# A change to a kernel

A Trainium2 kernel in raw Bass. Each change is traced through the code before it is run; then its result is given, and at the end why.

## The inputs

From the reference program:

~~~python
D_MODEL = 1024
BATCH = 1
SEQ = 256
DEPTH = 2
DEC_BATCH = 8
DEC_SEQ = 1
PAST_LEN = 2048
PAGE_SIZE = 128
D_MIX = D_MODEL
C_CONV = 3 * D_MIX // 8
C_POOL = D_MIX // 4
C_ATT = D_MIX - C_CONV - C_POOL
HEAD_DIM = 64
N_HEADS = C_ATT // HEAD_DIM
CONV_W = 31
POOL_WINDOWS = (2, 4, 8, 16)
N_POOL_GROUPS = 4
POOL_GC = C_POOL // N_POOL_GROUPS
POOL_BUF = 15
DILATIONS = (1, 4, 16)
KEYS_PER_PATTERN = 128
N_PAT = 3
SEG = KEYS_PER_PATTERN + 1
MAX_WINDOW = 2048
ROPE_THETA = 10000.0
EPS = 1e-6
Q_BLOCK = 64
D_IN = 3 * C_CONV + 2 * C_POOL + 4 * C_ATT
kernel_name = "hymba_conv_pool_dilated_decoder_step"
_drawn_inputs = setup_inputs
def setup_inputs(seed: int = 0) -> dict:
    key = jax.random.key(seed)
    ks = jax.random.split(key, 20)
    f32 = jnp.float32
    win_buf = min(MAX_WINDOW, PAST_LEN)
    n = lambda i, shape, s: s * jax.random.normal(ks[i], shape, f32)
    return {
        "x_prompt": n(0, (BATCH, SEQ, D_MODEL), 1.0),
        "x_sample": n(1, (DEC_BATCH, DEC_SEQ, D_MODEL), 1.0),
        "state_conv": n(2, (DEPTH, DEC_BATCH, CONV_W - 1, C_CONV), 0.5),
        "state_pool": n(3, (DEPTH, DEC_BATCH, POOL_BUF, C_POOL), 0.6),
        "cache_k_win": n(4, (DEPTH, DEC_BATCH, win_buf, N_HEADS, HEAD_DIM), 1.0),
        "cache_v_win": n(5, (DEPTH, DEC_BATCH, win_buf, N_HEADS, HEAD_DIM), 0.6),
        "norm_g": 1.0 + n(6, (DEPTH, D_MODEL), 0.05),
        "w_in": n(7, (DEPTH, D_MODEL, D_IN), D_MODEL ** -0.5),
        "conv_w": n(8, (DEPTH, CONV_W, C_CONV), CONV_W ** -0.5),
        "conv_b": n(9, (DEPTH, C_CONV), 0.02),
        "ln_g": 1.0 + n(10, (DEPTH, C_CONV), 0.05),
        "ln_b": n(11, (DEPTH, C_CONV), 0.02),
        "pool_w": n(12, (DEPTH, N_POOL_GROUPS, POOL_GC, POOL_GC), POOL_GC ** -0.5),
        "pool_scale": 1.0 + n(13, (DEPTH, C_POOL), 0.1),
        "q_norm_g": 1.0 + n(14, (DEPTH, HEAD_DIM), 0.05),
        "k_norm_g": 1.0 + n(15, (DEPTH, HEAD_DIM), 0.05),
        "w_out": n(16, (DEPTH, D_MIX, D_MODEL), 0.5 * D_MIX ** -0.5),
    }
def setup_inputs(seed=0):
    import zlib
    import numpy as np
    out = dict(_drawn_inputs(seed))
    spreads = {}
    factors = {'conv_b': 8.0, 'ln_g': 6.088, 'ln_b': 8.0, 'pool_scale': 3.163, 'q_norm_g': 21.592}
    for name, (base, spread) in spreads.items():
        noise = np.random.default_rng([zlib.crc32(name.encode()), seed]).standard_normal(out[name].shape)
        drawn = base * np.exp(spread * noise) if base else spread * noise
        out[name] = __import__('jax').numpy.asarray(drawn.astype(out[name].dtype))
    for name, factor in factors.items():
        out[name] = (out[name] * factor).astype(out[name].dtype)
    return out
~~~

## The kernel

This version passes the check below. Parts that the changes do not touch are left out, as marked.

~~~python
from contextlib import ExitStack
import numpy as np
import concourse.bass as bass
from concourse import mybir
F32 = mybir.dt.float32
ALU = mybir.AluOpType
ACT = mybir.ActivationFunctionType
AX = mybir.AxisListType
P = 128
DEPTH, D_MODEL, SEQ, NS, PAST = 2, 1024, 256, 8, 2048
C_CONV, C_POOL, C_ATT, HD = 384, 256, 384, 64
NH = C_ATT // HD
CONV_W, POOL_BUF, POOL_WINDOWS = 31, 15, (2, 4, 8, 16)
DILATIONS, KEYS = (1, 4, 16), 128
EPS = 1e-6
D_IN = 3 * C_CONV + 2 * C_POOL + 4 * C_ATT
T = SEQ + NS
KD = D_MODEL // P
CT, PT_, AT = C_CONV // P, C_POOL // P, C_ATT // P
TAIL = CONV_W - 1
PER_S = P // NS
PAIRS = NS // 2
SAMPLE_ORDER = [s + PAIRS * e for s in range(PAIRS) for e in range(2)]
SCALE = float(HD) ** -0.5
MASKED = -1e30
GATHER = []
# ... lines 27 to 31 left out
SLOTS = sum(g[2] for g in GATHER)
NEW = SLOTS
SCORE_CUTS = [(a, a + 4) for a in range(0, SLOTS, 4)]
COL = {}
_c = 0
for _n, _w in (("a_val", C_CONV), ("a_glu", C_CONV), ("a_gate", C_CONV), ("b_val", C_POOL), ("b_gate", C_POOL),
               ("q", C_ATT), ("k", C_ATT), ("v", C_ATT), ("c_gate", C_ATT)):
    COL[_n] = _c
    _c += _w
ROW_CW = 0
ROW_PS = CONV_W * CT
HALVED = ROW_PS + PT_
ROW_CB = HALVED
ROW_LG = ROW_CB + CT
ROW_LB = ROW_LG + CT
ROW_NG = ROW_LB + CT
ROW_QN = ROW_NG + KD
ROW_KN = ROW_QN + 1
ROWS = ROW_KN + 1
PROJ = []
# ... lines 52 to 54 left out
PROJ += [("q", t, "w1", t * P) for t in range(AT)]
PROJ += [("k", t, "w1", C_ATT + t * P) for t in range(AT)]
PROJ += [("v", t, "w1", 2 * C_ATT + t * P) for t in range(AT)]
PROJ += [("c_gate", t, "w0", 2 * C_POOL + t * P) for t in range(AT)]
PROJ += [("b_val", t, "w0", t * P) for t in range(PT_)]
PROJ += [("b_gate", t, "w0", C_POOL + t * P) for t in range(PT_)]
NPROJ = len(PROJ)
PIDX = {(g, t): n for n, (g, t, _, _) in enumerate(PROJ)}
GATES = [(g, t) for g, t, _, _ in PROJ if g in ("a_glu", "a_gate", "c_gate", "b_gate")]
GATE_USED = {"a_glu": "u_ok", "c_gate": "sig_c_ok", "a_gate": "sig_a_ok", "b_gate": "sig_b_ok"}
NGATES = len(GATES)
TANH_SET, LOG_SET = "exp_and_others", "natural_log_exp_and_others"
RING = 3
NRING = NPROJ + KD
assert NRING % RING == 0
CONV_TAPS = CONV_W * CT
# ... lines 71 to 73 left out
SV_CUTS = [(0, 8), (8, 16), (16, SLOTS + 1)]
# ... lines 75 to 87 left out
}
def taps_of(counts, done):
    left, out = list(counts), []
    while sum(left):
        t = max(range(CT), key=lambda i: (left[i] > 0, not (out and out[-1][1] == i), left[i]))
        out.append((done[t], t))
        done[t] += 1
        left[t] -= 1
    return out
SCHEDULE = ["par", "rms"]
TAPS = []
_done = [0] * CT
for _n in range(NPROJ):
    SCHEDULE.append(("proj", _n))
    _steps = list(_behind.get(_n, []))
    if PROJ[_n][0] in ("a_glu", "a_gate", "c_gate", "b_gate"):
        _at = [i for i, _s in enumerate(_steps) if _s[0] == "score"]
        _steps.insert(_at[0] + 1 if _at else 0, ("gate", _n))
    SCHEDULE += _steps
    if _n in _taps:
        _new = taps_of(_taps[_n], _done)
        SCHEDULE.append(("conv", len(TAPS), len(TAPS) + len(_new)))
        TAPS += _new
assert _done == [CONV_W] * CT, _done
SCHEDULE += [("wout", m) for m in range(KD)]
TR = {}
for _s in SCHEDULE:
    if _s in ("par", "st0", "st1", "qb", "kb", "vb", "conv_p", "conv_s", "pool_ps", "spT") or \
            (isinstance(_s, tuple) and _s[0] in ("vtok", "ktok", "probT")):
        TR[_s] = len(TR)
NTR = len(TR)
ST = {}
for _s in SCHEDULE:
    if _s in ("rms", "ln1", "ln2") or (isinstance(_s, tuple) and _s[0] == "norm"):
        ST[_s] = len(ST)
NST = len(ST)
NRT = 2 * AT + PT_
TABLE_BEFORE = {("proj", 0): TANH_SET, ("norm", 0): LOG_SET, ("proj", PIDX[("c_gate", 0)]): TANH_SET,
                "ln2": LOG_SET, ("proj", PIDX[("b_gate", 0)]): TANH_SET, ("wout", 0): LOG_SET}
assert set(TABLE_BEFORE) <= set(SCHEDULE)
ACT_SCHEDULE = [_s for _s in SCHEDULE if _s != "ln2"]
ACT_SCHEDULE.insert(ACT_SCHEDULE.index(("proj", PIDX[("b_gate", 0)])), "ln2")
HALF_ROWS, PIECE_ROWS = 1008, 3
HALVES = [(kind, s, h) for kind in ("k", "v") for s in range(NS) for h in range(2)]
BULK_DMAS = DEPTH * len(HALVES) + 2
XROUNDS = 5
def sample_rows(s):
    first = 2 * PER_S * (s // 2) + s % 2
    return slice(first, first + 2 * PER_S - 1, 2)
def multiplicity(off):
    return sum((off >= 0) & (off % d == 0) & (off <= d * KEYS) for d in DILATIONS)
def constants():
    f = np.float32
    half = HD // 2
    inv = np.power(f(10000.0), -np.arange(half, dtype=f) / f(half)).astype(f)
    pos = np.concatenate([np.arange(SEQ), np.full(NS, PAST)]).astype(f)
    ang = (pos[None, :] * inv[:, None]).astype(f)
    part = np.arange(P)
    cos, sin = np.cos(ang)[part % half].astype(f), np.sin(ang)[part % half].astype(f)
    ident = np.eye(P, dtype=f)
    heads = (part[:, None] // HD == part[None, :] // HD).astype(f)
    rot = np.zeros((P, P), f)
    for m in range(P):
        rot[m + half if m % HD < half else m - half, m] = -1.0 if m % HD < half else 1.0
    def log_of(c):
        return np.where(c > 0, np.log(np.maximum(c, 1)), MASKED).astype(f)
    i, j = part[:, None], np.arange(SEQ)[None, :]
    bias = np.concatenate([log_of(multiplicity(i - j[:, :P])), log_of(multiplicity(P + i - j))], axis=1)
    sample, a = 2 * (part // (2 * PER_S)) + part % 2, part[:, None] % (2 * PER_S) // 2
# ... lines 157 to 171 left out
    return at, np.ascontiguousarray(np.concatenate(list(parts.values()), axis=1))
def trunk_program(nc, ins, const, const_at, outs):
    (y_prompt, y_sample, o_conv_p, o_pool_p, o_k_p, o_v_p, o_conv_s, o_pool_s, o_k_s, o_v_s) = outs
    with ExitStack() as ctx:
        def sb(name, shape):
            return ctx.enter_context(nc.sbuf_tensor(name, shape, F32))
        def bank(name):
            return ctx.enter_context(nc.psum_tensor(name, [P, 512], F32))
        def sem(name):
            return ctx.enter_context(nc.semaphore(name))
        cst = sb("cst", [P, const.shape[1]])
        C = {name: cst[:, a:b] for name, (a, b) in const_at.items()}
        ones = sb("ones", [P, P])
        w0 = sb("w0", [P, KD, 3 * C_CONV])
        w1 = sb("w1", [P, KD, 3 * C_ATT])
        wbuf = {"w0": w0, "w1": w1}
        kv = sb("kv", [P, SLOTS, C_ATT])
        x_tok = kv[:, :, :].rearrange("p a b -> p (a b)")
        xT = sb("xT", [P, KD, T])
# ... lines 191 to 206 left out
        vT = sb("vT", [P, AT, T])
        v_tok = sb("v_tok", [P, 2, C_ATT])
        k_tok = sb("k_tok", [P, 2, C_ATT])
        qb = sb("qb", [P, C_ATT])
        kvb = sb("kvb", [P, 2, C_ATT])
        rep = sb("rep", [P, AT, P])
        prod = flat[:, 0:C_ATT]
        ssc = sb("ssc", [P, SLOTS + 1, NH])
        spr = sb("spr", [P, SLOTS + 1, NH])
        spm = sb("spm", [P, (SLOTS + 1) * NH, NS])
        spsum = sb("spsum", [P, NH * NS])
        srl = sb("srl", [NH * NS, 1])
        so = sb("so", [P, C_ATT])
        mx = sb("mx", [P, 4, 32])
        mx2 = sb("mx2", [P, 2])
# ... lines 222 to 244 left out
        ps = bank("ps")
        prt = bank("prt")
        psc = bank("psc")
        ptr = bank("ptr")
        po = bank("po")
        per = {}
        S = {}
        for name, n in dict(
                par_in=10 * 16, st_in=2 * 16, pw_in=4 * 16, q_in=16, v_w_in=16, b_in=16, c_in=16,
                a_val_in=16, a_gate_in=16, a_in=16, wo_in=16, k_in=3 * NS * 16, v_in=3 * NS * 16,
                v_out=16, k_out=16, new_out=4 * 16, tail_out=4 * 16, state_out=2 * 16,
                pj_full=NRING, pj_free0=NRING // RING, pj_free1=NRING // RING, pj_free2=NRING // RING,
                tr_full=NTR, tr_free=NTR, st_full=NST, st_free=NST, rt_full=NRT, rt_free=NRT,
                sc_full=NH + 1, sc_free=NH + 1, o_full=NH, o_free=AT,
                xsq=KD, r_h_ok=1, h_ok=KD, qk_raw=2 * AT, qk_r=2 * AT, qk_ok=2 * AT,
                v_raw=AT, rep_ok=3, sig_ok=NGATES, u_ok=CT, sig_c_ok=AT, sig_a_ok=CT, sig_b_ok=PT_,
                nmax_ok=NH, p_raw=NH, p_ok=NH, kprod_ok=len(SCORE_CUTS), ks_used=len(SCORE_CUTS), ssub=1, sexp=1, spm_ok=1, so_ok=1,
                conv_ok=CONV_TAPS, yc_ok=1,
                ysq=1, rstd_ok=1, z_ok=1, ztanh=1, b_val_ok=PT_, pd_ok=1,
                mix_a=1, mix_b=PT_, mix_c=AT, mix_s=1, xT_ok=KD).items():
            S[name] = sem(name)
            per[name] = n
        early_in, const_in, x_in = sem("early_in"), sem("const_in"), sem("x_in")
        squared, diagonal_ok = sem("squared"), sem("diagonal_ok")
        bulk_out, y_out = sem("bulk_out"), sem("y_out")
        zeroed, x_turned, x_copied = sem("zeroed"), sem("x_turned"), sem("x_copied")
        y_turned, y_copied = sem("y_turned"), sem("y_copied")
        dve_done = sem("dve_done")
        block = ctx.enter_context(nc.Block())
        START = ("pj_free0", "pj_free1", "pj_free2", "tr_free", "rt_free", "sc_free", "o_free")
        first = {name: 1 for name in START}
        def nth(l, name, n):
            return l * per[name] + n + first.get(name, 0)
        cache = {"k": ins["cache_k_win"], "v": ins["cache_v_win"]}
        @block.sync
        def _(sp):
            def one(name, l):
                return ins[name][bass.ds(l, 1)]
            def gather(kind, l, name, used=None):
                at = 0
                for lo, d, n in GATHER:
                    if used is not None:
                        last = next(i for i, (a, b) in enumerate(SCORE_CUTS) if b >= at + n)
                        sp.wait_ge(S[used], nth(l, used, last + 1))
                    for s in SAMPLE_ORDER:
                        rows = one(f"cache_{kind}_win", l)[:, s, lo:lo + d * n * PER_S]
                        rows = rows.rearrange("o (a b e) h d -> (o a) b e (h d)", a=PER_S, e=d)[:, :, 0, :]
                        sp.dma_start(kv[sample_rows(s), at:at + n, :], rows).then_inc(S[name], 16)
                    at += n
            def weights(l, buf, at, w_name, c0, n, name):
                sp.dma_start(buf[:, :, at:at + n],
                             one(w_name, l)[:, :, c0:c0 + n].rearrange("o (k p) n -> p (o k) n", p=P))\
                    .then_inc(S[name], 16)
            def params(l):
                sp.wait_ge(S["tr_full"], nth(l - 1, "tr_full", TR["par"] + 1))
                for r0, name, pat in ((ROW_CW, "conv_w", "o w (t c) -> (o w t) c"), (ROW_CB, "conv_b", "o (t c) -> (o t) c"),
                                      (ROW_LG, "ln_g", "o (t c) -> (o t) c"), (ROW_LB, "ln_b", "o (t c) -> (o t) c"),
                                      (ROW_PS, "pool_scale", "o (t c) -> (o t) c"), (ROW_NG, "norm_g", "o (t c) -> (o t) c")):
                    src = one(name, l).rearrange(pat, c=P)
                    sp.dma_start(prow[r0:r0 + src.shape[0], :], src).then_inc(S["par_in"], 16)
                for r0, name in ((ROW_QN, "q_norm_g"), (ROW_KN, "k_norm_g")):
                    for h in range(2):
                        sp.dma_start(prow[r0:r0 + 1, h * HD:(h + 1) * HD], one(name, l)).then_inc(S["par_in"], 16)
            def states(l):
                sp.wait_ge(S["tr_full"], nth(l - 1, "tr_full", TR["st1"] + 1))
                sp.dma_start(st_conv[:, :, :], one("state_conv", l).rearrange("o (r s) w c -> (o s w) r c", r=2)
                             ).then_inc(S["st_in"], 16)
                sp.dma_start(st_pool[:, :], one("state_pool", l).rearrange("o s w c -> (o s w) c")).then_inc(S["st_in"], 16)
            early = const_at["eps"][1]
            sp.dma_start(x_tok[:, 0:2 * D_MODEL].rearrange("p (r d) -> p r d", r=2),
                         ins["x_prompt"].rearrange("b (r p) d -> p (b r) d", p=P)).then_inc(x_in, 16)
            sp.dma_start(x_tok[0:NS, 2 * D_MODEL:3 * D_MODEL],
                         ins["x_sample"].rearrange("s t d -> (s t) d")).then_inc(x_in, 16)
            sp.dma_start(cst[:, 0:early], const[:, 0:early]).then_inc(early_in, 16)
            weights(0, w0, 0, "w_in", COL["a_val"], 2 * C_CONV, "a_val_in")
            sp.dma_start(cst[:, early:], const[:, early:]).then_inc(const_in, 16)
            for l in range(DEPTH):
                if l > 0:
                    sp.wait_ge(S["pj_full"], nth(l - 1, "pj_full", NPROJ))
                    weights(l, w0, 0, "w_in", COL["a_val"], 3 * C_CONV, "a_in")
                else:
                    weights(l, w0, 2 * C_CONV, "w_in", COL["a_gate"], C_CONV, "a_gate_in")
                sp.wait_ge(zeroed, 1)
                if l > 0:
                    sp.wait_ge(S["rt_full"], nth(l, "rt_full", 0))
                for g in range(len(POOL_WINDOWS)):
                    r = 64 * (g % 2)
                    sp.dma_start(pw[r:r + 64, g // 2, r:r + 64], one("pool_w", l)[:, g].rearrange("o c d -> (o c) d"))\
                        .then_inc(S["pw_in"], 16)
                sp.wait_ge(x_copied, XROUNDS)
                if l > 0:
                    sp.wait_ge(S["sc_full"], nth(l - 1, "sc_full", NH + 1))
                gather("k", l, "k_in")
                sp.wait_ge(S["pj_full"], nth(l, "pj_full", PIDX[("a_gate", CT - 1)] + 1))
                weights(l, w0, 0, "w_in", COL["b_val"], 2 * C_POOL, "b_in")
                gather("v", l, "v_in", "ks_used")
                for name, out, keep in (("state_conv", o_conv_s, TAIL - 1), ("state_pool", o_pool_s, POOL_BUF - 1)):
                    sp.dma_start(out[bass.ds(l, 1), :, 0:keep].rearrange("o s w c -> (o s) (w c)"),
                                 one(name, l)[:, :, 1:keep + 1].rearrange("o s w c -> (o s) (w c)"))\
                        .then_inc(S["state_out"], 16)
                if l < DEPTH - 1:
                    params(l + 1)
                    states(l + 1)
            for r in range(2):
                sp.wait_ge(y_copied, 2 * r + 2)
                sp.dma_start(y_prompt.rearrange("b (r p) d -> r p (b d)", p=P)[r], x_tok[:, r * D_MODEL:(r + 1) * D_MODEL]).then_inc(y_out, 16)
            sp.wait_ge(y_copied, XROUNDS)
            sp.dma_start(y_sample.rearrange("s t d -> (s t) d"), x_tok[0:NS, 2 * D_MODEL:3 * D_MODEL]).then_inc(y_out, 16)
            sp.wait_ge(bulk_out, 16 * BULK_DMAS)
            for name in ("v_out", "k_out", "new_out", "tail_out", "state_out"):
                sp.wait_ge(S[name], DEPTH * per[name])
            sp.wait_ge(y_out, 48)
        @block.gpsimd
        def _(pool):
            for name in START:
                pool.sem_inc(S[name], 1)
            pool.wait_ge(S["a_gate_in"], 16)
            for l in reversed(range(DEPTH)):
                for kind, s, h in HALVES:
                    cache, out = (ins["cache_k_win"], o_k_s) if kind == "k" else (ins["cache_v_win"], o_v_s)
                    a, b = h * HALF_ROWS, (h + 1) * HALF_ROWS
                    dst = out[l, s, a:b].rearrange("(c e r) h d -> c e (r h d)", c=16, r=PIECE_ROWS)
                    src = cache[l, s, a + 1:b + 1].rearrange("(c e r) h d -> c e (r h d)", c=16, r=PIECE_ROWS)
                    pool.dma_start(dst, src, max_dma_last_dim=PIECE_ROWS * C_ATT * 4).then_inc(bulk_out, 16)
            for cache, out in ((ins["cache_k_win"], o_k_s), (ins["cache_v_win"], o_v_s)):
                pool.dma_start(out.rearrange("l s t h d -> (l s) (t h d)")[:, 2 * HALF_ROWS * C_ATT:(PAST - 1) * C_ATT],
                               cache.rearrange("l s t h d -> (l s) (t h d)")[:, (2 * HALF_ROWS + 1) * C_ATT:]).then_inc(bulk_out, 16)
        @block.tensor
        def _(pe):
            def turn(out, in_, rows):
                return nc.tensor.transpose(out, in_, C["ident"][0:rows, 0:rows])
            pe.wait_ge(early_in, 16)
            pe.wait_ge(x_in, 32)
            for u in range(XROUNDS):
                if u >= 2:
                    pe.wait_ge(x_copied, u - 1)
                out = (psc, po)[u % 2]
                if u < 4:
                    r, k0 = u // 2, 4 * (u % 2)
                    for k in range(4):
                        col = r * D_MODEL + (k0 + k) * P
                        last = turn(out[:, k * P:(k + 1) * P], x_tok[:, col:col + P], P)
                else:
                    for k in range(KD):
                        col = 2 * D_MODEL + k * P
                        last = turn(out[:, k * NS:(k + 1) * NS], x_tok[0:NS, col:col + P], NS)
                last.then_inc(x_turned, 1)
            def sum_squares(k):
                return nc.tensor.matmul(ps[:, 0:T], ones[:, :], hT[:, k, :], start=(k == 0), stop=(k == KD - 1))
            pe.wait_ge(diagonal_ok, 1)
            nc.tensor.matmul(ps[:, 0:P], ones[:, :], diagonal[:, 0:P], start=True, stop=True)
            nc.tensor.matmul(ps[:, P:SEQ], ones[:, :], diagonal[:, P:SEQ], start=True, stop=True)
            nc.tensor.matmul(ps[:, SEQ:T], ones[0:NS, :], diagonal[0:NS, SEQ:T], start=True, stop=True).then_inc(S["st_full"], 1)
            for l in range(DEPTH):
                def tr_use(step):
                    pe.wait_ge(S["tr_free"], nth(l, "tr_free", TR[step]))
                for step in SCHEDULE:
                    kind = step[0] if isinstance(step, tuple) else step
                    if kind == "par":
                        pe.wait_ge(S["par_in"], nth(l, "par_in", per["par_in"]))
# ... lines 405 to 414 left out
                    elif kind == "st1":
# ... lines 416 to 420 left out
                        last.then_inc(S["tr_full"], 1)
                    elif kind == "proj":
                        n = step[1]
                        group, t, buf, col = PROJ[n]
                        if t == 0:
                            if group[0] == "a":
                                if l == 0 and group != "a_glu":
                                    pe.wait_ge(S[f"{group}_in"], 16)
                                else:
                                    pe.wait_ge(S["a_in"], 16 * l)
                            elif group == "v":
# ... lines 432 to 443 left out
                    elif kind == "norm":
                        i = step[1]
                        if l == 0 and i == 0:
                            pe.wait_ge(const_in, 16)
                        pe.wait_ge(S["qk_raw"], nth(l, "qk_raw", i + 1))
# ... lines 449 to 452 left out
                    elif kind in ("vtok", "ktok"):
                        j = step[1]
                        if kind == "vtok":
                            pe.wait_ge(S["v_raw"], nth(l, "v_raw", AT))
                        else:
                            pe.wait_ge(S["qk_ok"], nth(l, "qk_ok", 2 * AT))
                        tr_use(step)
                        for t in range(AT):
                            src = vT[:, t, j * P:(j + 1) * P] if kind == "vtok" else qk[:, AT + t, j * P:(j + 1) * P]
                            last = turn(ptr[:, t * P:(t + 1) * P], src, P)
                        last.then_inc(S["tr_full"], 1)
# ... lines 464 to 498 left out
                    elif kind == "spv":
# ... lines 500 to 505 left out
                        for j in range(a, b):
                            v = kv[:, j, :] if j < NEW else kvb[:, 1, :]
                            nc.tensor.matmul(psc[0:NH * NS, 0:C_ATT], spm[:, j * NH:(j + 1) * NH, :].rearrange("p h s -> p (h s)"), v,
                                             start=(j == 0), stop=(j == SLOTS))
                        if b == SLOTS + 1:
                            nc.tensor.matmul(psc[0:NH * NS, C_ATT:C_ATT + 1], spsum[:, :], ones[:, 0:1], start=True, stop=True)\
                                .then_inc(S["sc_full"], 1)
                    elif kind == "spT":
# ... lines 514 to 549 left out
                    elif kind == "ln2":
# ... lines 551 to 554 left out
                        last.then_inc(S["st_full"], 1)
                    elif kind == "wout":
                        m = step[1]
                        n = NPROJ + m
# ... lines 559 to 561 left out
                        for k in range(KD):
                            if m == 0 and k == 0:
                                pe.wait_ge(S["mix_a"], nth(l, "mix_a", 1))
                            if m == 0 and k == CT + PT_:
                                pe.wait_ge(S["mix_c"], nth(l, "mix_c", AT))
                                pe.wait_ge(S["mix_s"], nth(l, "mix_s", 1))
                            if m == 0 and k == CT:
                                pe.wait_ge(S["mix_b"], nth(l, "mix_b", PT_))
                            last = nc.tensor.matmul(pj[n % RING][:, 0:T], w1[:, k, m * P:(m + 1) * P], mix[:, k, :],
# ... lines 571 to 577 left out
                        if m == KD - 1:
                            pe.wait_ge(S["xsq"], nth(l, "xsq", KD))
                            sum_squares(m).then_inc(S["st_full"], 1)
            pe.wait_ge(S["xT_ok"], nth(DEPTH - 1, "xT_ok", KD))
            for u in range(XROUNDS):
                if u >= 2:
# ... lines 584 to 586 left out
                if u < 4:
                    for k in range(4):
                        last = turn(out[:, k * P:(k + 1) * P], xT[:, k0 + k, r * P:(r + 1) * P], P)
                    last.then_inc(y_turned, 1)
                else:
                    for k in range(4):
                        turn(out[0:NS, k * P:(k + 1) * P], xT[:, k, SEQ:T], P)
# ... lines 594 to 597 left out
        def _(act):
            A = nc.scalar.activation
            nc.scalar.preload_act_table_set(LOG_SET)
            for r0, name, pat in ((ROW_CW, "conv_w", "o w (t c) -> (o w t) c"), (ROW_CB, "conv_b", "o (t c) -> (o t) c"),
                                  (ROW_LG, "ln_g", "o (t c) -> (o t) c"), (ROW_LB, "ln_b", "o (t c) -> (o t) c"),
                                  (ROW_PS, "pool_scale", "o (t c) -> (o t) c"), (ROW_NG, "norm_g", "o (t c) -> (o t) c")):
                src = ins[name][bass.ds(0, 1)].rearrange(pat, c=P)
                act.dma_start(prow[r0:r0 + src.shape[0], :], src).then_inc(S["par_in"], 16)
            for r0, name in ((ROW_QN, "q_norm_g"), (ROW_KN, "k_norm_g")):
                for h in range(2):
                    act.dma_start(prow[r0:r0 + 1, h * HD:(h + 1) * HD], ins[name][bass.ds(0, 1)]).then_inc(S["par_in"], 16)
            act.wait_ge(x_in, 32)
            act.wait_ge(early_in, 16)
            unused = hT[:, :, :].rearrange("p k c -> p (k c)")
            for r in range(2):
                A(unused[:, r * D_MODEL:(r + 1) * D_MODEL], x_tok[:, r * D_MODEL:(r + 1) * D_MODEL], ACT.Square,
                  accum_out=x_sum[:, r:r + 1])
            A(mix[0:NS, :, :].rearrange("p k c -> p (k c)")[:, 0:D_MODEL], x_tok[0:NS, 2 * D_MODEL:3 * D_MODEL], ACT.Square,
              accum_out=x_sum[0:NS, 2:3]).then_inc(squared, 1)
            act.wait_ge(squared, 1)
            def weights(l, buf, at, w_name, c0, n, name):
                act.dma_start(buf[:, :, at:at + n],
                              ins[w_name][bass.ds(l, 1)][:, :, c0:c0 + n].rearrange("o (k p) n -> p (o k) n", p=P))\
                    .then_inc(S[name], 16)
            act.dma_start(st_conv[:, :, :], ins["state_conv"][bass.ds(0, 1)].rearrange("o (r s) w c -> (o s w) r c", r=2)
                          ).then_inc(S["st_in"], 16)
            act.dma_start(st_pool[:, :], ins["state_pool"][bass.ds(0, 1)].rearrange("o s w c -> (o s w) c")).then_inc(S["st_in"], 16)
            act.wait_ge(S["a_val_in"], 16)
            weights(0, w1, 0, "w_in", COL["q"], 3 * C_ATT, "q_in")
            for l in range(DEPTH):
                def rsqrt_of(dst, src, scale, free_n, ok_sem, n):
                    A(dst, src, ACT.Ln, scale=scale, bias=C["eps"]).then_inc(S["st_free"], 1)
                    act.wait_ge(S["st_free"], nth(l, "st_free", free_n))
                    A(dst, dst, ACT.Exp, scale=-0.5).then_inc(S[ok_sem], 1)
                    act.wait_ge(S[ok_sem], nth(l, ok_sem, n))
                for step in ACT_SCHEDULE:
                    kind = step[0] if isinstance(step, tuple) else step
                    if step in TABLE_BEFORE:
                        nc.scalar.preload_act_table_set(TABLE_BEFORE[step])
                    if kind == "st0":
                        act.wait_ge(S["tr_full"], nth(l, "tr_full", TR[step] + 1))
                        A(u_smp[:, 0:2, :, 0:TAIL], ptr[:, 0:480].rearrange("p (t s w) -> p t s w", t=2, s=NS), ACT.Copy,
                          scale=2.0).then_inc(S["tr_free"], 1)
                        act.wait_ge(S["tr_free"], nth(l, "tr_free", TR[step] + 1))
                    elif kind == "st1":
                        act.wait_ge(S["tr_full"], nth(l, "tr_full", TR[step] + 1))
                        A(u_smp[:, 2, :, 0:TAIL], ptr[:, 0:240].rearrange("p (s w) -> p s w", s=NS), ACT.Copy, scale=2.0)
                        nc.scalar.copy(p_smp[:, :, :, 0:POOL_BUF],
                                            ptr[:, 240:480].rearrange("p (t s w) -> p t s w", t=2, s=NS)).then_inc(S["tr_free"], 1)
                        act.wait_ge(S["tr_free"], nth(l, "tr_free", TR[step] + 1))
                    elif kind == "rms":
                        act.wait_ge(S["st_full"], nth(l, "st_full", ST[step] + 1))
                        rsqrt_of(r_h[:, :], ps[:, 0:T], 1.0 / D_MODEL, ST[step] + 1, "r_h_ok", 1)
                    elif kind == "proj":
                        n = step[1]
                        group, t, _, _ = PROJ[n]
# ... lines 654 to 656 left out
                        if group in "qk":
                            i = n - PIDX[("q", 0)]
                            if i >= 2:
                                act.wait_ge(S["qk_ok"], nth(l, "qk_ok", i - 1))
                            A(sq[:, i % 2, :], src, ACT.Square)
                            gain = par[:, ROW_QN:ROW_QN + 1] if group == "q" else par[:, ROW_KN:ROW_KN + 1]
                            if i == 0:
                                act.wait_ge(S["tr_free"], nth(l, "tr_free", TR["par"] + 1))
# ... lines 665 to 673 left out
                        elif (group, t) in GATES:
# ... lines 675 to 682 left out
                            if (group, t) == ("a_gate", CT - 1):
                                weights(l, w0, 2 * C_POOL, "w_in", COL["c_gate"], C_ATT, "c_in")
                        elif group == "b_val":
                            nc.scalar.copy(p_ext[:, t, POOL_BUF:], src[:, 0:SEQ])
# ... lines 687 to 693 left out
                    elif kind in ("vtok", "ktok"):
                        j = step[1]
                        tok, out, name = (v_tok, o_v_p, "v_out") if kind == "vtok" else (k_tok, o_k_p, "k_out")
                        if j == 0 and l > 0:
                            act.wait_ge(S[name], l * per[name])
                        act.wait_ge(S["tr_full"], nth(l, "tr_full", TR[step] + 1))
                        nc.scalar.copy(tok[:, j, :], ptr[:, 0:C_ATT]).then_inc(S["tr_free"], 1)
                        act.wait_ge(S["tr_free"], nth(l, "tr_free", TR[step] + 1))
                        if j == 1:
                            act.dma_start(out[bass.ds(l, 1)].rearrange("l b (r p) h d -> p (l b r) (h d)", p=P),
                                          tok[:, :, :]).then_inc(S[name], 16)
                    elif kind in ("rep_q", "rep_k", "rep_v"):
# ... lines 706 to 708 left out
                        elif kind == "rep_k":
                            act.wait_ge(S["qk_ok"], nth(l, "qk_ok", 2 * AT))
                            act.wait_ge(S["tr_full"], nth(l, "tr_full", TR["qb"] + 1))
                            i, src = 1, qk[:, AT:2 * AT]
                        else:
                            act.wait_ge(S["tr_full"], nth(l, "tr_full", TR["kb"] + 1))
                            i, src = 2, vT[:, :]
# ... lines 716 to 721 left out
                    elif kind in ("kb", "vb"):
                        j = 0 if kind == "kb" else 1
                        if kind == "kb" and l > 0:
                            act.wait_ge(S["new_out"], l * per["new_out"])
                        act.wait_ge(S["tr_full"], nth(l, "tr_full", TR[step] + 1))
                        nc.scalar.copy(kvb[:, j, :], ptr[:, 0:C_ATT]).then_inc(S["tr_free"], 1)
                        act.wait_ge(S["tr_free"], nth(l, "tr_free", TR[step] + 1))
                        out = (o_k_s, o_v_s)[j]
                        for r in range(2):
                            act.dma_start(out[bass.ds(l, 1), r:NS:2, PAST - 1].rearrange("l s h d -> (l s) (h d)"),
# ... lines 732 to 751 left out
                    elif kind in ("conv_p", "conv_s", "pool_ps"):
                        if kind == "conv_p" and l > 0:
                            act.wait_ge(S["tail_out"], l * per["tail_out"])
                        copies = {"conv_p": ((t_conv_p, ptr[0:TAIL, 0:C_CONV], o_conv_p, None),),
# ... lines 756 to 758 left out
                        act.wait_ge(S["tr_full"], nth(l, "tr_full", TR[step] + 1))
                        for dst, src, _, _ in copies:
                            last = A(dst[:, :], src, ACT.Copy, scale=0.5 if kind in ("conv_p", "conv_s") else 1.0)
                        last.then_inc(S["tr_free"], 1)
                        act.wait_ge(S["tr_free"], nth(l, "tr_free", TR[step] + 1))
                        for dst, _, out, row in copies:
                            o = out[bass.ds(l, 1)].rearrange("l b w c -> (l b w) c") if row is None else \
                                out[bass.ds(l, 1), :, row].rearrange("l s c -> (l s) c")
                            act.dma_start(o, dst[:, :]).then_inc(S["tail_out"], 16)
                    elif kind == "ln1":
                        act.wait_ge(S["yc_ok"], nth(l, "yc_ok", 1))
                        A(lns, yc[:, :, :], ACT.Square).then_inc(S["ysq"], 1)
                        act.wait_ge(S["ysq"], nth(l, "ysq", 1))
                    elif kind == "ln2":
                        act.wait_ge(S["st_full"], nth(l, "st_full", ST[step] + 1))
                        rsqrt_of(r_h[:, :], ps[:, 0:T], 1.0 / C_CONV, ST[step] + 1, "rstd_ok", 1)
                    elif kind == "ln3":
                        act.wait_ge(S["z_ok"], nth(l, "z_ok", 1))
                        A(lns, yc[:, :, :], ACT.Tanh, scale=0.5).then_inc(S["ztanh"], 1)
                        act.wait_ge(S["ztanh"], nth(l, "ztanh", 1))
                    elif kind == "wout":
                        m = step[1]
                        act.wait_ge(S["xT_ok"], nth(l, "xT_ok", m + 1))
                        A(hT[:, m, :], xT[:, m, :], ACT.Square).then_inc(S["xsq"], 1)
                        if l + 1 < DEPTH and m == 5:
                            act.wait_ge(S["pj_full"], nth(l, "pj_full", NPROJ + 6))
                            weights(l + 1, w1, 0, "w_in", COL["q"], 2 * C_ATT, "q_in")
                        if l + 1 < DEPTH and m == KD - 1:
                            act.wait_ge(S["pj_full"], nth(l, "pj_full", NRING))
                            weights(l + 1, w1, 2 * C_ATT, "w_in", COL["v"], C_ATT, "v_w_in")
                        if m == KD - 1:
                            act.wait_ge(S["xsq"], nth(l, "xsq", KD))
            for u in range(XROUNDS):
                act.wait_ge(y_turned, u + 1)
                src = (psc, po)[u % 2]
                r, k0 = u // 2, 4 * (u % 2)
                if u < 4:
                    nc.scalar.copy(x_tok[:, r * D_MODEL + k0 * P:r * D_MODEL + (k0 + 4) * P], src[:, :]).then_inc(y_copied, 1)
                else:
                    nc.scalar.copy(x_tok[0:NS, 2 * D_MODEL:2 * D_MODEL + 512], src[0:NS, :])
                    nc.scalar.copy(x_tok[0:NS, 2 * D_MODEL + 512:3 * D_MODEL], ptr[0:NS, :]).then_inc(y_copied, 1)
        @block.vector
        def _(dve):
            V = nc.vector
            V.memset(ones[:, :], 1.0)
            V.memset(u_ext[:, :, 0:TAIL], 0.0)
            V.memset(p_ext[:, :, 0:POOL_BUF], 0.0)
            V.memset(mx[:, :, :], 0.0)
            V.memset(so[:, :], 0.0)
            V.memset(pw[:, :, :], 0.0).then_inc(zeroed, 1)
            dve.wait_ge(zeroed, 1)
            dve.wait_ge(early_in, 16)
            dve.wait_ge(squared, 1)
            for r in range(2):
                V.tensor_scalar(diagonal[:, r * P:(r + 1) * P], C["ident"], x_sum[:, r:r + 1], None, ALU.mult)
            V.tensor_scalar(diagonal[0:NS, SEQ:T], C["ident"][0:NS, 0:NS], x_sum[0:NS, 2:3], None, ALU.mult).then_inc(diagonal_ok, 1)
            dve.wait_ge(diagonal_ok, 1)
            for u in range(XROUNDS):
                dve.wait_ge(x_turned, u + 1)
                src = (psc, po)[u % 2]
                if u < 4:
                    r, k0 = u // 2, 4 * (u % 2)
                    V.tensor_copy(xT[:, k0:k0 + 4, r * P:(r + 1) * P], src[:, :].rearrange("p (k c) -> p k c", k=4))\
                        .then_inc(x_copied, 1)
                else:
                    V.tensor_copy(xT[:, :, SEQ:T], src[:, 0:KD * NS].rearrange("p (k c) -> p k c", k=KD)).then_inc(x_copied, 1)
            dve.wait_ge(x_copied, XROUNDS)
            for l in range(DEPTH):
                chain = [0]
                def link(ins):
                    chain[0] += 1
                    ins.then_inc(dve_done, 1)
                    dve.wait_ge(dve_done, l * DVE_LINKS + chain[0])
                def sigmoid(group, t):
                    e = GATES.index((group, t))
                    dve.wait_ge(S["sig_ok"], nth(l, "sig_ok", e + 1))
                    return ex[:, e % 2, :]
                for step in SCHEDULE:
                    kind = step[0] if isinstance(step, tuple) else step
                    if kind == "par":
                        dve.wait_ge(S["tr_full"], nth(l, "tr_full", TR[step] + 1))
# ... lines 840 to 848 left out
                    elif kind == "norm":
                        i = step[1]
                        if l == 0 and i == 0:
                            dve.wait_ge(const_in, 16)
                        dve.wait_ge(S["qk_raw"], nth(l, "qk_raw", i + 1))
# ... lines 854 to 861 left out
                    elif kind == "gate":
# ... lines 863 to 866 left out
                        if group == "a_glu":
# ... lines 868 to 874 left out
                            dve.sem_inc(S[f"pj_free{(n - 1) % RING}"], 1)
                        elif group in ("c_gate", "a_gate", "b_gate"):
                            dst, name = {"c_gate": (sig_c, "sig_c_ok"), "a_gate": (sig_a, "sig_a_ok"), "b_gate": (sig_b, "sig_b_ok")}[group]
                            s = sigmoid(group, t)
                            V.scalar_tensor_tensor(out=dst[:, t, :], in0=s, scalar=1.0, in1=src,
                                                   op0=ALU.add, op1=ALU.mult).then_inc(S[name], 1)
                            dve.wait_ge(S[name], nth(l, name, t + 1))
                            dve.sem_inc(free, 1)
                    elif kind == "qb":
                        dve.wait_ge(S["tr_full"], nth(l, "tr_full", TR[step] + 1))
                        V.tensor_copy(qb[:, :], ptr[:, 0:C_ATT]).then_inc(S["tr_free"], 1)
                        dve.wait_ge(S["tr_free"], nth(l, "tr_free", TR[step] + 1))
                    elif kind == "score":
# ... lines 888 to 949 left out
                    elif step == ("spv", len(SV_CUTS) - 1):
                        dve.wait_ge(S["sc_full"], nth(l, "sc_full", NH + 1))
                        rows = NH * NS
                        link(V.reciprocal(srl[:, :], psc[0:rows, C_ATT:C_ATT + 1]))
                        V.tensor_scalar(so[0:rows, :], psc[0:rows, 0:C_ATT], srl[:, :], None, ALU.mult).then_inc(S["so_ok"], 1)
                        dve.wait_ge(S["so_ok"], nth(l, "so_ok", 1))
                        dve.sem_inc(S["sc_free"], 1)
# ... lines 957 to 985 left out
                    elif kind == "pool":
                        dve.wait_ge(S["b_val_ok"], nth(l, "b_val_ok", PT_))
                        L = POOL_BUF + SEQ
# ... lines 989 to 1047 left out
DVE_LINKS = 40
_INS = ["x_prompt", "x_sample", "state_conv", "state_pool", "cache_k_win", "cache_v_win", "norm_g", "w_in", "conv_w",
        "conv_b", "ln_g", "ln_b", "pool_w", "pool_scale", "q_norm_g", "k_norm_g", "w_out"]
_OUTS = [(1, SEQ, D_MODEL), (NS, 1, D_MODEL), (DEPTH, 1, TAIL, C_CONV), (DEPTH, 1, POOL_BUF, C_POOL),
         (DEPTH, 1, SEQ, NH, HD), (DEPTH, 1, SEQ, NH, HD), (DEPTH, NS, TAIL, C_CONV), (DEPTH, NS, POOL_BUF, C_POOL),
         (DEPTH, NS, PAST, NH, HD), (DEPTH, NS, PAST, NH, HD)]
def kernel(**inputs):
# ... lines 1055 to 1057 left out
    arrays, ins = {}, {}
    for name in _INS:
        a = np.ascontiguousarray(inputs[name])
        arrays[f"in_{name}"] = a
        ins[name] = nc.dram_tensor(f"in_{name}", a.shape, F32, kind="ExternalInput").ap()
    at, table = constants()
    arrays["in_const"] = table
    const = nc.dram_tensor("in_const", table.shape, F32, kind="ExternalInput").ap()
    outs = [nc.dram_tensor(f"out_{i}", s, F32, kind="ExternalOutput").ap() for i, s in enumerate(_OUTS)]
# ... lines 1067 to 1070 left out
~~~

## The check

Each version is built for the chip and then run in the instruction-level simulator with its race detector on. The run must end, and the outputs must be finite and agree with the reference within bounds. A version can fail by a data race, a semaphore race, a deadlock, NaN or inf, wrong values, a read of memory that it has not written, or a refusal by the build. The simulator fills memory that was never written with NaN and refuses most reads of bytes that still belong to an earlier tile.

## Change 1, to the kernel above

~~~diff
--- before.py
+++ after.py
@@ -129,7 +129,9 @@
 ACT_SCHEDULE.insert(ACT_SCHEDULE.index(("proj", PIDX[("b_gate", 0)])), "ln2")
 HALF_ROWS, PIECE_ROWS = 1008, 3
 HALVES = [(kind, s, h) for kind in ("k", "v") for s in range(NS) for h in range(2)]
-BULK_DMAS = DEPTH * len(HALVES) + 2
+ACT_AFTER = {("proj", PIDX[("b_gate", 0)]): 3, ("wout", 0): 2, ("wout", 2): 2, ("wout", 4): 1}
+ACT_HALVES = sum(ACT_AFTER.values())
+BULK_DMAS = DEPTH * len(HALVES) + 2 - ACT_HALVES
 XROUNDS = 5
 def sample_rows(s):
     first = 2 * PER_S * (s // 2) + s % 2
@@ -266,7 +268,7 @@
             per[name] = n
         early_in, const_in, x_in = sem("early_in"), sem("const_in"), sem("x_in")
         squared, diagonal_ok = sem("squared"), sem("diagonal_ok")
-        bulk_out, y_out = sem("bulk_out"), sem("y_out")
+        bulk_out, last_out, y_out = sem("bulk_out"), sem("last_out"), sem("y_out")
         zeroed, x_turned, x_copied = sem("zeroed"), sem("x_turned"), sem("x_copied")
         y_turned, y_copied = sem("y_turned"), sem("y_copied")
         dve_done = sem("dve_done")
@@ -351,6 +353,7 @@
             sp.wait_ge(y_copied, XROUNDS)
             sp.dma_start(y_sample.rearrange("s t d -> (s t) d"), x_tok[0:NS, 2 * D_MODEL:3 * D_MODEL]).then_inc(y_out, 16)
             sp.wait_ge(bulk_out, 16 * BULK_DMAS)
+            sp.wait_ge(last_out, 16 * ACT_HALVES)
             for name in ("v_out", "k_out", "new_out", "tail_out", "state_out"):
                 sp.wait_ge(S[name], DEPTH * per[name])
             sp.wait_ge(y_out, 48)
@@ -360,7 +363,7 @@
                 pool.sem_inc(S[name], 1)
             pool.wait_ge(S["a_gate_in"], 16)
             for l in reversed(range(DEPTH)):
-                for kind, s, h in HALVES:
+                for kind, s, h in HALVES if l > 0 else HALVES[:-ACT_HALVES]:
                     cache, out = (ins["cache_k_win"], o_k_s) if kind == "k" else (ins["cache_v_win"], o_v_s)
                     a, b = h * HALF_ROWS, (h + 1) * HALF_ROWS
                     dst = out[l, s, a:b].rearrange("(c e r) h d -> c e (r h d)", c=16, r=PIECE_ROWS)
@@ -624,6 +627,13 @@
             act.dma_start(st_pool[:, :], ins["state_pool"][bass.ds(0, 1)].rearrange("o s w c -> (o s w) c")).then_inc(S["st_in"], 16)
             act.wait_ge(S["a_val_in"], 16)
             weights(0, w1, 0, "w_in", COL["q"], 3 * C_ATT, "q_in")
+            last_copies = iter(HALVES[-ACT_HALVES:])
+            def copy_half(kind, s, h):
+                cache, out = (ins["cache_k_win"], o_k_s) if kind == "k" else (ins["cache_v_win"], o_v_s)
+                a, b = h * HALF_ROWS, (h + 1) * HALF_ROWS
+                dst = out[0, s, a:b].rearrange("(c e r) h d -> c e (r h d)", c=16, r=PIECE_ROWS)
+                src = cache[0, s, a + 1:b + 1].rearrange("(c e r) h d -> c e (r h d)", c=16, r=PIECE_ROWS)
+                act.dma_start(dst, src, max_dma_last_dim=PIECE_ROWS * C_ATT * 4).then_inc(last_out, 16)
             for l in range(DEPTH):
                 def rsqrt_of(dst, src, scale, free_n, ok_sem, n):
                     A(dst, src, ACT.Ln, scale=scale, bias=C["eps"]).then_inc(S["st_free"], 1)
@@ -788,6 +798,9 @@
                             weights(l + 1, w1, 2 * C_ATT, "w_in", COL["v"], C_ATT, "v_w_in")
                         if m == KD - 1:
                             act.wait_ge(S["xsq"], nth(l, "xsq", KD))
+                    if l == DEPTH - 1 and step in ACT_AFTER:
+                        for _ in range(ACT_AFTER[step]):
+                            copy_half(*next(last_copies))
             for u in range(XROUNDS):
                 act.wait_ge(y_turned, u + 1)
                 src = (psc, po)[u % 2]
~~~

### Trace

1. The hunks in order.
   - Constants: `ACT_AFTER` and `ACT_HALVES` are new, and `BULK_DMAS` drops by `ACT_HALVES`.
   - Semaphores: `last_out` is allocated beside `bulk_out`.
   - Sync: one added wait, `sp.wait_ge(last_out, 16 * ACT_HALVES)`.
   - Gpsimd: the loop for layer 0 runs `HALVES[:-ACT_HALVES]`.
   - Scalar preamble: `last_copies` and `copy_half`, a DRAM to DRAM copy from `cache_k_win` or `cache_v_win` into `o_k_s` or `o_v_s`.
   - Scalar step loop: calls to `copy_half` after the steps in `ACT_AFTER`, in the last layer only.
   - No SBUF or PSUM buffer is touched.

2. Constants. `PIDX` is defined above the new dictionary. The keys are `("proj", PIDX[("b_gate", 0)])`, `("wout", 0)`, `("wout", 2)` and `("wout", 4)`, which are four different tuples. The sum is 3 + 2 + 2 + 1 = 8. `HALVES` has 2 kinds × 8 samples × 2 halves = 32 entries, so `BULK_DMAS` is 2·32 + 2 − 8 = 58. The name `ACT_AFTER` leaves the enum `ACT` alone.

3. Does gpsimd issue exactly 58? The loop is `for l in reversed(range(DEPTH))`. At l = 1 the conditional expression gives all 32 halves. At l = 0 it gives `HALVES[:-8]`, which is 24. The two tail copies after the loop bring it to 58. The final value of `bulk_out` is 58·16 = 928, and sync waits for `16 * BULK_DMAS` = 928. An old total of 66 would have hung here, but the constant moved with the loop.

4. Which halves move? In `HALVES` the k entries are 0 to 15 and the v entries 16 to 31. The last eight are indices 24 to 31: `("v", 4, 0)`, `("v", 4, 1)`, and so on to `("v", 7, 1)`. `iter(HALVES[-ACT_HALVES:])` holds these eight. Gpsimd at l = 0 stops at index 23, `("v", 3, 1)`. `copy_half` uses `out[0, ...]` and `cache[0, ...]`, so layer 0 is the one written although the calls come while l = 1. Gpsimd at l = 1 covers all of layer 1. Every half of both layers is therefore written once.

5. Do the scalar calls consume exactly eight? The added `if l == DEPTH - 1 and step in ACT_AFTER` stands at the indentation of the step loop, after the chain of branches.
   - `ACT_SCHEDULE` is `SCHEDULE` with `"ln2"` moved to just before `("proj", PIDX[("b_gate", 0)])`. It still holds that projection step once and each `("wout", m)` for m = 0 to 7 once.
   - At l = 0 nothing is issued.
   - At l = 1 the projection step issues `("v",4,0)`, `("v",4,1)`, `("v",5,0)`; `("wout", 0)` issues `("v",5,1)`, `("v",6,0)`; `("wout", 2)` issues `("v",6,1)`, `("v",7,0)`; `("wout", 4)` issues `("v",7,1)`.
   - That is eight calls on eight items, so `next` does not run dry.
   - Every step is a string or a tuple, both hashable. Parts of the scalar branches are left out; nothing printed skips the end of the loop body.

6. Shapes of one copy. The slice a:b has 1008 rows. With c = 16 and r = 3, e = 1008 / 48 = 21, so dst and src are both [16, 21, 3·6·64 = 1152]. The last dimension is 1152·4 = 4608 bytes, which equals `PIECE_ROWS * C_ATT * 4`, the limit passed in. For h = 1 the source rows are 1009 to 2016 out of 2048, in bounds.
   - Is the copy legal from the scalar queue? It is a plain copy, fp32 to fp32, with no cast or accumulate; the Trainium skill's DMA page assigns plain transfers to SP or ACT and reserves casts and accumulates for GpSimd.
   - The outer dimension 16 gives k = 16 engines with 21 descriptors each plus the completion one. The same page's limit of 65,535 per engine on these queues is far away.

7. Could the moved copies collide with another DRAM write? They write `o_v_s[0, 4..7, 0:2016]`.
   - The gpsimd tail copy starts at element `2 * HALF_ROWS * C_ATT`, row 2016, and ends before row 2047.
   - The new token goes to row `PAST - 1` = 2047, for both r.
   - Halves h = 0 and h = 1 meet at row 1008 without overlap.
   - The scalar queue's own eight copies are disjoint from each other, so no order among them is needed.
   - The sources are external inputs, which the printed code only reads; overlapping reads with the gathers in layer 0 are harmless.
   No two writers share a byte.

8. Completion. Each call does `.then_inc(last_out, 16)`, so the total is 8·16 = 128. Sync waits for `16 * ACT_HALVES` = 128 at the end. Several transfers in flight share the semaphore; could partial counts from different ones satisfy the wait early? Partial counts confuse a wait for an intermediate multiple, but 128 is the sum of all increments that exist. The wait can only be met when every engine share of all eight has landed. No other line increments, clears or waits on `last_out`. It is a single semaphore added to roughly a hundred listed names, under the 256 on the core, of which some are reserved.

9. Can the added instructions stall their neighbours into a cycle? `copy_half` contains no wait.
   - After the `b_gate` projection the scalar queue issues three transfers, then goes on with later steps. After `("wout", 0)` it issues two behind the Square that increments `xsq`.
   - In the last layer the weight loads at m == 5 and m == KD − 1 are guarded by `l + 1 < DEPTH`, so none of them queues behind the copies.
   - Transfers on the shared DMA engines can slow `tail_out` or the output stores, but not block them: a DMA already issued waits on nothing.
   - Sync's added wait sits after the `y_out` stores, and no line of the other engines' sections waits for anything sync does after it. The scalar queue reaches its eight calls without anything from that tail of sync.

10. Python names. In the scalar function `_` becomes a loop variable, as it already is through `group, t, _, _ = PROJ[n]`; nothing reads it. Inside `copy_half`, `kind`, `s`, `h`, `cache`, `out`, `a`, `b`, `dst` and `src` are its own parameters or locals, so the step loop's `kind` survives. `act`, `ins`, `o_k_s` and `o_v_s` come from enclosing scopes. The `for ... in X if c else Y:` header parses as a conditional expression.

11. Weighing. The riskiest new access is the write of `o_v_s[0, 4:8]` from a second queue, unordered with the gpsimd writes. `HALVES[:-ACT_HALVES]` makes the two sets disjoint, and the `last_out` wait for 128 closes completion. The counts 58 and 8 match their issuers. The remaining doubt is in left-out lines of the scalar branches. The forecast is a pass.

Verdict before the run: it passes the check (chance of passing: 94 in 100).

### Result

The version passed the check. It also gave the right result on a Trainium2 chip.

## Why change 1 passed

A near version failed with a semaphore race:

~~~text
SemaphoreRace: Activation (I-2015) increments semaphore 172:bulk_out from 928 to 944 and is not ordered after Pool (I-267)'s wait for it >= 736, which can be met by Pool (I-221) (incremented it to 16), Pool (I-222) (incremented it to 32), Pool (I-223) (incremented it to 48), Pool (I-224) (incremented it to 64), Pool (I-225) (incremented it to 80), Pool (I-226) (incremented it to 96), Pool (I-227) (incremented it to 112), Pool (I-228) (incremented it to 128), Pool (I-229) (incremented it to 144), Pool (I-230) (incremented it to 160), Pool (I-231) (incremented it to 176), Pool (I-232) (incremented it to 192), Pool (I-233) (incremented it to 208), Pool (I-234) (incremented it to 224), Pool (I-2 [cut]
~~~

From that version to this one (the hunks that bear on the fault; one other is left out):

~~~diff
--- before.py
+++ after.py
@@ -132,5 +132,5 @@
 ACT_AFTER = {("proj", PIDX[("b_gate", 0)]): 3, ("wout", 0): 2, ("wout", 2): 2, ("wout", 4): 1}
 ACT_HALVES = sum(ACT_AFTER.values())
-BULK_DMAS = DEPTH * len(HALVES) + 2
+BULK_DMAS = DEPTH * len(HALVES) + 2 - ACT_HALVES
 XROUNDS = 5
 def sample_rows(s):
@@ -269,5 +269,5 @@
         early_in, const_in, x_in = sem("early_in"), sem("const_in"), sem("x_in")
         squared, diagonal_ok = sem("squared"), sem("diagonal_ok")
-        bulk_out, y_out = sem("bulk_out"), sem("y_out")
+        bulk_out, last_out, y_out = sem("bulk_out"), sem("last_out"), sem("y_out")
         zeroed, x_turned, x_copied = sem("zeroed"), sem("x_turned"), sem("x_copied")
         y_turned, y_copied = sem("y_turned"), sem("y_copied")
@@ -354,4 +354,5 @@
             sp.dma_start(y_sample.rearrange("s t d -> (s t) d"), x_tok[0:NS, 2 * D_MODEL:3 * D_MODEL]).then_inc(y_out, 16)
             sp.wait_ge(bulk_out, 16 * BULK_DMAS)
+            sp.wait_ge(last_out, 16 * ACT_HALVES)
             for name in ("v_out", "k_out", "new_out", "tail_out", "state_out"):
                 sp.wait_ge(S[name], DEPTH * per[name])
@@ -633,5 +634,5 @@
                 dst = out[0, s, a:b].rearrange("(c e r) h d -> c e (r h d)", c=16, r=PIECE_ROWS)
                 src = cache[0, s, a + 1:b + 1].rearrange("(c e r) h d -> c e (r h d)", c=16, r=PIECE_ROWS)
-                act.dma_start(dst, src, max_dma_last_dim=PIECE_ROWS * C_ATT * 4).then_inc(bulk_out, 16)
+                act.dma_start(dst, src, max_dma_last_dim=PIECE_ROWS * C_ATT * 4).then_inc(last_out, 16)
             for l in range(DEPTH):
                 def rsqrt_of(dst, src, scale, free_n, ok_sem, n):
~~~

The easiest place to break was the semaphore of the moved copies. In the near version `copy_half` ended in `.then_inc(bulk_out, 16)`, the semaphore that gpsimd's own copies raise.

The message names Activation's increment from 928 to 944, unordered with Pool (I-267)'s wait for 736. Gpsimd issues 64 − 8 + 2 = 58 copies, and 58·16 = 928, so Activation's is the 59th. Pool's first 46 copies, I-221 onwards, make 46·16 = 736.

No printed gpsimd line waits on `bulk_out`; the wait is the one the message names, on I-267. Nothing orders Activation's copies after it or after the increments it counts, so another queue's counts could meet it. The Trainium skill's DMA page warns of this: when DMAs in flight share a semaphore, a wait can pass before an earlier one has landed.

Here the line is `act.dma_start(dst, src, max_dma_last_dim=PIECE_ROWS * C_ATT * 4).then_inc(last_out, 16)`. `bulk_out` keeps one issuing engine and the total 928 that `BULK_DMAS` gives. `last_out` reaches 8·16 = 128, and sync's `sp.wait_ge(last_out, 16 * ACT_HALVES)` needs all of it. In the earlier passing kernel only gpsimd raised `bulk_out`. The rule comes from the message and that page.

The trace in hindsight. The forecast was right. Step 8 decided it: the only printed wait on `last_out` asks for the full 128. Steps 3 to 7 rightly settle the counts and the disjoint writes.

Step 8 is false in "roughly a hundred listed names": 67 names in the dictionary and 13 single semaphores make 80 before the change, 81 after.

The trace never asked what sharing `bulk_out` would have cost, and step 11 put the main risk in the DRAM writes instead. The doubt about left-out scalar lines, in steps 5 and 11, is settled by the pass.

To carry over. When some DMAs of a group move to another issuing engine, check whether they still raise the old semaphore: counts from a second queue, ordered neither after a wait on it nor after the increments that wait counts, can meet that wait, even one that the printed kernel does not show.
